# A change to a kernel

A Trainium2 kernel in Tile. Each change is traced through the code before it is run; then its result is given, and at the end why.

## The inputs

From the reference program:

~~~python
D_MODEL = 1024
BATCH = 1
SEQ = 2048
DEPTH = 1
CTX_LEN = 256
GRID_W = 64
EXPAND = 2
D_MIX = EXPAND * D_MODEL
D_S5 = D_MIX // 2
D_LRU = D_MIX - D_S5
S5_GROUP = 16
S5_GROUPS = D_S5 // S5_GROUP
S5_STATE = 64
LRU_HEADS = 16
LRU_HEAD_DIM = D_LRU // LRU_HEADS
LRU_C = 8.0
CONV_W = 4
CONV_PAD = (1, 2)
N_DIR = 2
EPS = 1e-6
kernel_name = "hybrid_s5_rglru_prefix_block"
~~~

The reference program's inputs, by name, type and shape:

~~~text
x: float32 [1, 2048, 1024]
c: float32 [1, 1024]
ctx: float32 [1, 256, 1024]
c_ctx: float32 [1024]
w_mod: float32 [1, 1024, 3072]
b_mod: float32 [1, 3072]
norm_g: float32 [1, 1024]
w_in: float32 [1, 1024, 4096]
s5_a_re: float32 [1, 2, 64, 64]
s5_a_im: float32 [1, 2, 64, 64]
s5_log_step: float32 [1, 2, 64]
s5_b_re: float32 [1, 2, 64, 64, 16]
s5_b_im: float32 [1, 2, 64, 64, 16]
s5_c_re: float32 [1, 2, 64, 16, 64]
s5_c_im: float32 [1, 2, 64, 16, 64]
s5_d: float32 [1, 1024]
s5_w_glu: float32 [1, 1024, 1024]
s5_b_glu: float32 [1, 1024]
lru_conv_w: float32 [1, 4, 1024]
lru_conv_b: float32 [1, 1024]
lru_w_a: float32 [1, 2, 16, 64, 64]
lru_b_a: float32 [1, 2, 1024]
lru_w_x: float32 [1, 2, 16, 64, 64]
lru_b_x: float32 [1, 2, 1024]
lru_lam: float32 [1, 2, 1024]
w_out: float32 [1, 2048, 1024]
final_g: float32 [1024]
~~~

## The kernel

This version passes the check below. Parts that the changes do not touch are left out, as marked.

~~~python
import math
from contextlib import ExitStack
from itertools import chain, islice
import concourse.bass as bass
import concourse.tile as tile
from concourse import mybir
from concourse.masks import make_identity
F32 = mybir.dt.float32
F32R = mybir.dt.float32r
AF = mybir.ActivationFunctionType
ALU = mybir.AluOpType
PSUM = bass.MemoryType.PSUM
DRAM = bass.MemoryType.DRAM
P = 128
D = 1024
KT = 8
L = 2048
LC = 256
ROWS = 32
EPS = 1e-6
G = 64
NCH = 144
T = 16
TWO_PI = 2.0 * math.pi
def merge(main, *sides):
    acc = [0.0] * len(sides)
    for _ in main:
        for i, (gen, rate) in enumerate(sides):
            acc[i] += rate
            while acc[i] >= 1.0:
                acc[i] -= 1.0
                next(gen, None)
def drain(gen):
    if gen is not None:
        for _ in gen:
            pass
class Block:
    def __init__(self, tc, ios):
        self.tc, self.nc = tc, tc.nc
        self.io = ios
    def constants(self, cp):
        nc, io = self.nc, self.io
        self.ident = cp.tile([P, P], F32, name="ident")
        make_identity(nc, self.ident)
        self.eps = cp.tile([P, 1], F32, name="eps")
        nc.vector.memset(self.eps, EPS)
        self.col = {}
    def columns(self, cp, tmp, rows, eng, silu=False):
        nc = self.nc
        n = sum(k for _, k in rows)
        st = tmp.tile([P, P], F32, tag="vst", bufs=2, name="vst")
        off = 0
# ... lines 53 to 57 left out
        ps = self.psT.tile([P, 512], F32, tag="t", name="psv")
# ... lines 59 to 61 left out
        off = 0
# ... lines 63 to 75 left out
    def lam_consts(self, cp, tmp):
# ... lines 77 to 79 left out
        ab, z, s, s2, acc, mx = (t(n) for n in ("lab", "lz", "ls", "ls2", "lacc", "lmx"))
# ... lines 81 to 85 left out
        v.reciprocal(out=s, in_=s)
# ... lines 87 to 92 left out
        v.tensor_mul(out=acc, in0=acc, in1=s)
        v.scalar_tensor_tensor(out=acc, in0=acc, scalar=2.0, in1=mx, op0=ALU.mult, op1=ALU.add)
        self.c8h = cp.tile([P, 16], F32, name="c8h")
        self.nc8 = cp.tile([P, 16], F32, name="nc8")
        v.tensor_scalar(out=self.c8h, in0=acc, scalar1=4.0, scalar2=None, op0=ALU.mult)
        v.tensor_scalar(out=self.nc8, in0=acc, scalar1=-8.0, scalar2=None, op0=ALU.mult)
    def adaln(self, cp, tmp):
        nc, v = self.nc, self.nc.vector
        wm = self.io["w_mod"].rearrange("o (k p) n -> p (o k) n", p=P)
        sc = self.cond = cp.tile([P, KT, 2], F32, name="cond")
        v.tensor_copy(out=sc[:, :, 0], in_=self.col["c"])
        v.tensor_copy(out=sc[:, :, 1], in_=self.col["c_ctx"])
# ... lines 105 to 107 left out
        for ch in range(9):
            row = None
            if ch < 8:
                w = tmp.tile([P, KT, 256], F32, tag="wmod", bufs=3, name="wmod")
                nc.sync.dma_start(out=w, in_=wm[:, :, ch * 256:(ch + 1) * 256])
                ps = self.psM.tile([P, 512], F32, tag="mm", name="psm")
                for k in range(KT):
                    nc.tensor.matmul(ps[0:2, :256], lhsT=sc[:, k, :], rhs=w[:, k, :], start=(k == 0), stop=(k == KT - 1))
                row = tmp.tile([2, 256], F32, tag="modrow", bufs=2, name="modrow")
                v.tensor_copy(out=row, in_=ps[0:2, :256])
            if prev is not None:
                for i in range(2):
                    nc.tensor.transpose(pm[:, 2 * ch - 2 + i, :], prev[:, i * P:(i + 1) * P], self.ident[0:2, 0:2])
            prev = row
            yield
        self.ga = cp.tile([P, 2, KT], F32, name="ga")
        self.sh = cp.tile([P, 2, KT], F32, name="sh")
        bm = self.col["b_mod"]
        for s in range(2):
            v.tensor_add(out=self.sh[:, s, :], in0=pm[:, 0:8, s], in1=bm[:, 0:8])
# ... lines 128 to 142 stand in the diff
                v.tensor_scalar(out=acc, in0=w, scalar1=c, scalar2=None, op0=ALU.mult)
            else:
                v.scalar_tensor_tensor(out=acc, in0=w, scalar=c, in1=acc, op0=ALU.mult, op1=ALU.add)
            yield
        for n in range(2):
# ... lines 148 to 155 stand in the diff
        xs = []
        rs = tmp.tile([P, 4], F32, tag="rs", bufs=3, name="rs")
        for i, src in enumerate(srcs):
            x = tmp.tile([P, D], F32, tag="xrow", bufs=10 if not act else 4, name="xrow")
            src(x)
            sq = tmp.tile([P, D], mybir.dt.bfloat16, tag="xf", bufs=2, name="sq")
            nc.scalar.activation(out=sq, in_=x, func=AF.Square, accum_out=rs[:, i:i + 1])
            xs.append(x)
        nc.scalar.activation(out=rs[:, :n], in_=rs[:, :n], func=AF.Sqrt, scale=1.0 / D, bias=self.eps)
        v.reciprocal(out=rs[:, :n], in_=rs[:, :n])
        for i, x in enumerate(xs):
            if act:
                nc.scalar.activation(out=x, in_=x, func=AF.Copy, scale=rs[:, i:i + 1])
            else:
                v.tensor_scalar(out=x, in0=x, scalar1=rs[:, i:i + 1], scalar2=None, op0=ALU.mult)
        yield
        w = n * P
        hi, lo = new()
        for k in range(KT):
# ... lines 175 to 177 left out
            xf = tmp.tile([P, 512], F32, tag="xf", bufs=2, name="xf")
            nc.scalar.activation(out=xf[:, :w], in_=ps[:, :w], func=AF.Identity, bias=self.sh[:, s, k:k + 1],
                                 scale=self.ga[:, s, k:k + 1])
            if act:
                nc.scalar.copy(out=hi[:, k, :w], in_=xf[:, :w])
            else:
                v.tensor_copy(out=hi[:, k, :w], in_=xf[:, :w])
            v.tensor_sub(out=lo[:, k, :w], in0=xf[:, :w], in1=hi[:, k, :w])
            if k % 4 == 3:
                yield
    def xrows(self, q, i):
        def load(t):
            xv = self.io["x"].rearrange("o (r c) d -> c (o r) d", c=64)
            self.nc.sync.dma_start(out=t, in_=xv[16 * q + 4 * i:16 * q + 4 * i + 4])
        return load
    def ctxrows(self, i):
        def load(t):
            self.nc.sync.dma_start(out=t, in_=self.io["ctx"][0, i * P:(i + 1) * P, :])
        return load
    def wload(self, src):
        raw = self.wp.tile([P, KT, P], F32, tag="wraw", bufs=2, name="wraw")
        self.nc.sync.dma_start(out=raw, in_=src)
        return raw
    def wsplit(self, raw, copy):
        lo = self.wp.tile([P, KT, P], F32R, tag="wlo", bufs=2, name="wlo")
        hi = self.wp.tile([P, KT, P], F32R, tag="whi", bufs=2, name="whi")
        copy(out=hi, in_=raw)
        self.nc.vector.tensor_sub(out=lo, in0=raw, in1=hi)
        return hi, lo
    def mm3(self, ps, whi, wlo, xhi, xlo, ks=range(KT)):
        nc = self.nc
        for k in ks:
            nc.tensor.matmul(ps, lhsT=whi(k), rhs=xhi(k), start=(k == 0), stop=False)
            nc.tensor.matmul(ps, lhsT=whi(k), rhs=xlo(k), start=False, stop=False)
            nc.tensor.matmul(ps, lhsT=wlo(k), rhs=xhi(k), start=False, stop=(k == KT - 1))
    def projections(self, half, kinds):
        nc = self.nc
        win = self.io["w_in"].rearrange("o (k p) n -> p (o k) n", p=P)
        base = {"u_s5": 0, "g_s5": D, "u_lru": 2 * D, "g_lru": 3 * D}
        def load(i):
            if i < len(blocks):
# ... lines 219 to 225 stand in the diff
            if group == ("g_s5",) and half:
                blocks += [("g_s5", b, [t]) for t in both for b in range(8)]
            else:
                blocks += [(kind, b, ["c"] + both if half == 0 and kind[0] == "u" else both)
                           for b in range(8) for kind in group]
        if half == 0:
            kind, n = kinds[0][0], int(2)
            blocks[:n] = [(kind, b, ["c", 0]) for b in range(n)] + [(kind, b, [1]) for b in range(n)]
        raw = load(0)
        w = split(raw, blocks[0][0])
        raw = load(1)
        for i, (kind, b, tiles) in enumerate(blocks):
# ... lines 238 to 245 stand in the diff
                ps = self.psM.tile([P, 512], F32, tag="mm", name="pp")
                for ks in (range(4), range(4, KT)):
                    self.mm3(ps[:, :n], lambda k: whi[:, k, :], lambda k: wlo[:, k, :],
                             lambda k: xh[:, k, :n], lambda k: xl[:, k, :n], ks)
                    if ks[0] == 0:
                        yield
                if kind in ("u_lru", "g_lru"):
                    o = self.stp.tile([P, 512], F32, tag="st2", bufs=2, name="ust")
                    if kind == "u_lru":
                        nc.scalar.copy(out=o[:, :n], in_=ps[:, :n])
                        pos = 0 if tl == "c" else LC + tl * 512
                        nc.scalar.dma_start(out=self.U[r, pos:pos + n], in_=o[:, :n])
                    else:
                        if half:
                            nc.scalar.activation(out=o, in_=ps, func=AF.Sigmoid)
                            nc.vector.tensor_mul(out=o, in0=ps, in1=o)
                        else:
                            nc.scalar.activation(out=o, in_=ps, func=AF.Silu)
# ... lines 264 to 272 stand in the diff
                    nc.scalar.activation(out=o.rearrange("p (j a r) -> p a j r", j=8, a=2),
                                         in_=ps.rearrange("p (a j r) -> p a j r", a=2, j=8), func=AF.Silu)
                    nc.scalar.dma_start(out=self.GS[tl, r].rearrange("d j c -> d (j c)"), in_=o)
                if tl == tiles[0] and i + 1 < len(blocks):
                    w = split(raw, blocks[i + 1][0])
# ... lines 278 to 297 stand in the diff
        tl_x = [(X0 + i * 512, 512) for i in range(4)]
# ... lines 299 to 316 stand in the diff
                v.scalar_tensor_tensor(out=xc, in0=ut[:, k:k + N], scalar=cw[:, k * 8 + b:k * 8 + b + 1],
                                       in1=xc, op0=ALU.mult, op1=ALU.add)
            return xc
        def gates(b, d, gw, xc, rr, gi):
            bias = [self.col[n][:, d * 8 + b:d * 8 + b + 1] for n in ("lru_b_a", "lru_b_x")]
            for o, n in [(0, X0)] + (tl_x if d == 0 else tl_x[::-1]):
                for w, dst in ((0, rr), (1, gi)):
                    pool, tag = ((self.psG, "g"), (self.psT, "t"))[w]
                    ps = pool.tile([P, 512], F32, tag=tag, name="pg")
                    nc.tensor.matmul(ps[:, :n], lhsT=gw[:, d, w, :], rhs=xc[:, o:o + n], start=True, stop=True)
                    nc.scalar.activation(out=dst[:, o:o + n], in_=ps[:, :n], func=AF.Sigmoid, bias=bias[w])
                yield
        def finish(b, aa, gi, tt):
            for d in range(2):
                v.scalar_tensor_tensor(out=tt[d], in0=aa[d], scalar=1.0, in1=tt[d], op0=ALU.add, op1=ALU.mult)
                v.tensor_mul(out=gi[d], in0=gi[d], in1=tt[d])
                yield
                f = (lambda t, s: t[:, s]) if d == 0 else (lambda t, s: t[:, s][:, ::-1])
                init = tt[d][:, LC - 1:LC] if d == 0 else tt[d][:, 0:1]
                v.tensor_tensor_scan(out=f(tt[d], c_), data0=f(aa[d], c_), data1=f(gi[d], c_), initial=0.0,
                                     op0=ALU.mult, op1=ALU.add)
                v.tensor_tensor_scan(out=f(tt[d], x_), data0=f(aa[d], x_), data1=f(gi[d], x_), initial=init,
                                     op0=ALU.mult, op1=ALU.add)
# ... lines 340 to 360 stand in the diff
                gi.append(big("gi", 3))
                for i, _ in enumerate(gates(b, d, gw, xc, rr[d], gi[d])):
                    if i % 2 == 0:
                        next(prev, None)
# ... lines 365 to 383 stand in the diff
        for _ in prev:
            yield
    def s5_params(self, sp, tmp):
        nc, v = self.nc, self.nc.vector
        S, B3 = [P, G], [P, G, T]
        tt = lambda n: tmp.tile(S, F32, tag="prm_" + n, bufs=1, name="prm_" + n)
        raw = {}
        for nm in ("s5_a_re", "s5_a_im"):
            st = tmp.tile([G, 2, 64], F32, tag="prm_st", bufs=2, name="prm_st")
            nc.sync.dma_start(out=st, in_=self.io[nm][0].rearrange("d g n -> g d n"))
            ps = self.psT.tile([P, 512], F32, tag="t", name="psp")
            nc.tensor.transpose(ps[:, :G], st.rearrange("g d n -> g (d n)"), self.ident[:G, :G])
            raw[nm] = tt(nm)
            v.tensor_copy(out=raw[nm], in_=ps[:, :G])
        step = tt("step")
        for d in range(2):
            nc.sync.dma_start(out=step[d * 64:(d + 1) * 64, :],
                              in_=self.io["s5_log_step"][0, d:d + 1, :].to_broadcast([64, G]))
        yield
        ar, ai = raw["s5_a_re"], raw["s5_a_im"]
        nc.scalar.activation(out=step, in_=step, func=AF.Exp)
        mag, th, k, sn, cs, t1 = tt("mag"), tt("th"), tt("k"), tt("sn"), tt("cs"), tt("t1")
        v.tensor_mul(out=mag, in0=ar, in1=step)
        nc.scalar.activation(out=mag, in_=mag, func=AF.Exp)
        v.tensor_mul(out=th, in0=ai, in1=step)
        MAGIC = 12582912.0
        v.tensor_scalar(out=k, in0=th, scalar1=1.0 / TWO_PI, scalar2=MAGIC, op0=ALU.mult, op1=ALU.add)
# ... lines 411 to 415 left out
        for c in (c1, c2, c3):
            v.scalar_tensor_tensor(out=th, in0=k, scalar=-c, in1=th, op0=ALU.mult, op1=ALU.add)
# ... lines 418 to 458 left out
        v.reciprocal(out=den, in_=den)
# ... lines 460 to 478 left out
        for nm, q, sign in (("s5_c_re", 0, 1.0), ("s5_c_im", 1, -1.0)):
            tv = self.CE[:, q].rearrange("p (a b) h -> p a (b h)", b=8)
            for half in range(2):
                st = self.stp.tile([P, 512], F32, tag="st2", bufs=2, name="cst").rearrange(
                    "p (a d n) -> p a d n", a=4, d=2)
                for d in range(2):
                    src = self.io[nm][0, d, half * 32:(half + 1) * 32].rearrange("(a b) h n -> (b h) a n", b=8)
# ... lines 486 to 506 left out
    def s5_tables(self, tp):
        nc, v = self.nc, self.nc.vector
        def product(o, sh, pR, pI, x, xsw):
            t = tp.tile(sh, F32, tag="ot", bufs=1, name="ot")
# ... lines 511 to 555 left out
        def store(gq, pk):
            kk = self.stp.tile([P, 512], F32, tag="st2", bufs=2, name="kk")
            nc.scalar.copy(out=kk[:, 0:240], in_=pk[1][:, 0:240])
            nc.scalar.copy(out=kk[:, 256:496], in_=pk[0][:, 16:256])
            k0 = kk[:, 240:256]
            v.scalar_tensor_tensor(out=k0, in0=self.dmask, scalar=self.dcol[:, gq:gq + 1], in1=pk[0][:, 0:16],
                                   op0=ALU.mult, op1=ALU.add)
            v.tensor_add(out=k0, in0=k0, in1=pk[1][:, 240:256])
            for q, n in ((0, 1), (1, 2), (3, 1)):
                r = 32 * q + q % 2 * 16
                nc.gpsimd.dma_start(out=self.KD[4 * gq + q:4 * gq + q + n].rearrange("g h l k -> (g h) (l k)"),
                                    in_=kk[r:r + 16 * n, 0:496])
        made, quads, done = {}, {}, None
        for gp in range(G // 2 + 4):
# ... lines 570 to 584 left out
    def s5_skip(self, cp, tmp):
        nc, v = self.nc, self.nc.vector
        st = tmp.tile([16, 4, 2, T], F32, name="dst")
        for e in range(2):
            nc.sync.dma_start(out=st[:, :, e], in_=self.flat("s5_d").rearrange("(a b h) -> a b h", b=4, h=T))
        ps = self.psT.tile([P, 512], F32, tag="t", name="psd")
# ... lines 591 to 596 left out
    def s5_inputs(self, gp, zt, hb):
        nc = self.nc
        for gl in range(32):
            g = hb * 32 + gl
            gi = gl % 2
# ... lines 602 to 608 left out
            ps = self.psM.tile([P, 512], F32, tag="mm", name="pw")
# ... lines 610 to 617 left out
            src = pw[:, :, 16:].rearrange("p c (q r) -> p c q r", q=4)
# ... lines 619 to 622 left out
    def load_u(self, gp, g):
        u = gp.tile([P, 2, 4, NCH], F32, tag="u", bufs=2, name="u")
        for kt in range(2):
            src = self.ZU[kt, g * 16:(g + 4) * 16].rearrange("(g h) j c -> (h j) g c", g=4)
            self.nc.sync.dma_start(out=u[:, kt], in_=src)
        return u
    def s5_scan(self, sp, zt, hb):
# ... lines 630 to 633 left out
        for s in range(NCH):
            cur, nxt = zt[:, :, :, s], zt[:, :, :, s + 1]
# ... lines 636 to 640 left out
    def s5_outputs(self, gp, go, zt, hb):
        nc = self.nc
        for gl in range(32):
            g = hb * 32 + gl
            gi = gl % 2
# ... lines 646 to 648 left out
            if gi == 0:
                e = gp.tile([P, 2, 2, T, T], F32, tag="t2", bufs=2, name="et")
                src = self.ED[g // 4].rearrange("p (c a) -> p c a", c=2)[:, :, g % 4 * 256:g % 4 * 256 + 512]
                nc.sync.dma_start(out=e.rearrange("p c g j h -> p c (g j h)"), in_=src)
                ps = self.psM.tile([P, 512], F32, tag="mm", name="py")
# ... lines 654 to 656 left out
            src = bass.AP(tensor=kd.tensor, offset=kd.offset, ap=[[31 * T, 16], [T, 8], [1, 24 * T]])
# ... lines 658 to 662 left out
            nc.scalar.copy(out=hv[64:128], in_=z[64:128][:, :, ::-1].rearrange("p c (r q) -> p c q r", q=4))
            for a in range(2):
                o = py[:, gi, a, :]
                ms = lambda t: t[:, a * 8:(a + 1) * 8, :].rearrange("p j h -> p (j h)")
                for i in range(2):
                    nc.tensor.matmul(o, lhsT=ms(m[:, i * 8:i * 8 + T]), rhs=u[:, i, 16:], start=(i == 0), stop=False)
                for i in range(2):
                    nc.tensor.matmul(o, lhsT=ms(e[:, i, gi]), rhs=h[:, i, :], start=False, stop=(i == 1))
            if gi == 1:
                y = self.stp.tile([P, 512], F32, tag="st2", bufs=2, name="y").rearrange("p (a n) -> p a n", a=4)
# ... lines 673 to 677 left out
    def whalf(self, pool, src, tag, out, n, gate=False, rp=None):
        nc = self.nc
        cs = slice(n * 512, (n + 1) * 512)
        w = pool.tile([P, 2, KT, 512], F32R, tag=tag, bufs=1, name=tag)
        hi, lo = w[:, 0], w[:, 1]
        out.append((hi, lo))
        def load(k):
            raw = (rp or self.stp).tile([P, 512], F32, tag="st2", bufs=2, name="wfraw")
            nc.sync.dma_start(out=raw, in_=src[k * P:(k + 1) * P, cs])
            return raw
        nxt = load(0)
        yield
        for k in range(KT):
            raw = nxt
            if k + 1 < KT:
                nxt = load(k + 1)
            if gate:
                nc.vector.tensor_mul(out=raw, in0=raw, in1=self.gt[:, cs])
            nc.scalar.copy(out=hi[:, k, :], in_=raw)
            nc.vector.tensor_sub(out=lo[:, k, :], in0=raw, in1=hi[:, k, :])
# ... lines 698 to 742 stand in the diff
                self.mm3(ps, lambda k: hi[:, k, :], lambda k: lo[:, k, :],
# ... lines 744 to 750 stand in the diff
        bg = self.col["s5_b_glu"]
        ZD = self.ZD.rearrange("(b p) j a c -> p b (j a c)", p=P)
        N = 256
        def load(jp):
            y = op.tile([P, KT, N], F32, tag="y3", bufs=3, name="y3")
            src = self.YT[:, :, jp].rearrange("(b g) h a c -> (g h) b (a c)", b=8)
            nc.sync.dma_start(out=y, in_=src)
            return y
        ys = {0: self.split(op, load(0))}
        raw = {1: load(1)}
        yield
        order = [(jp, c) for c in range(2) for jp in range(2)] + [(jp, c) for jp in range(2, 8) for c in range(2)]
        def store(jp, c):
            cs = slice(c * 4, c * 4 + 4)
            nc.scalar.dma_start(out=ZD[:, cs, jp * N:(jp + 1) * N], in_=ys[jp][0][:, cs, :])
        for i, (jp, c) in enumerate(order):
            y, yh, yl = ys[jp]
            ghi, glo = wg[c]
            for bl in range(4):
                b = c * 4 + bl
                if bl % 2 == 0:
                    gs = op.tile([P, 2, 4, 2, 32], F32, tag="gs", bufs=2, name="gs")
                    for e in range(2):
                        src = self.GS[:, (b + e) * P:(b + e + 1) * P, jp * 2:jp * 2 + 2, :]
                        nc.sync.dma_start(out=gs[:, e].rearrange("p q j c -> p q (j c)"),
                                          in_=src.rearrange("q p j c -> p q (j c)"))
                ps = self.psM.tile([P, 512], F32, tag="mm", name="pgl")
                bs = slice(bl * P, (bl + 1) * P)
                self.mm3(ps[:, :N], lambda k: ghi[:, k, bs], lambda k: glo[:, k, bs],
                         lambda k: yh[:, k, :], lambda k: yl[:, k, :])
                if bl == 3 and c == 1 and jp + 2 < 8:
                    raw[jp + 2] = load(jp + 2)
                sg = op.tile([P, N], F32, tag="sg", bufs=2, name="sg")
                nc.scalar.activation(out=sg, in_=ps[:, :N], func=AF.Sigmoid, bias=bg[:, b:b + 1])
# ... lines 785 to 787 left out
                if bl == 1 and i > 0:
                    store(*order[i - 1])
                if bl == 2 and i + 1 < len(order) and order[i + 1][0] not in ys:
                    ys[order[i + 1][0]] = self.split(op, raw[order[i + 1][0]])
                yield
        store(*order[-1])
    def split(self, op, y):
        yh = op.tile([P, KT, 256], F32R, tag="yh", bufs=2, name="yh")
        yl = op.tile([P, KT, 256], F32R, tag="yl", bufs=2, name="yl")
        for h in range(2):
            hs = slice(h * 4, h * 4 + 4)
            self.nc.scalar.copy(out=yh[:, hs], in_=y[:, hs])
            self.nc.vector.tensor_sub(out=yl[:, hs], in0=y[:, hs], in1=yh[:, hs])
        return y, yh, yl
    def tail(self, op, hp, ws):
        nc, v = self.nc, self.nc.vector
        fg = hp.tile([P, D], F32, name="fg")
        nc.sync.dma_start(out=fg, in_=self.flat("final_g").unsqueeze(0).to_broadcast([P, D]))
        out = self.io["out"].rearrange("o t d -> (o t) d")
        ZD = self.ZD.rearrange("(b p) j a c -> p b (j a c)", p=P)
        def load(jp):
            y = op.tile([P, KT, 256], F32, tag="y3", bufs=3, name="y3")
# ... lines 810 to 842 stand in the diff
        with ExitStack() as es:
            pool = lambda st, name, side="left", **k: st.enter_context(
                tc.tile_pool(name=name, bufs=k.pop("bufs", 1), **({} if "space" in k else {"side": side}), **k))
            dp = pool(es, "dram", space=DRAM)
            dt = lambda n, s: dp.tile(s, F32, name=n)
            self.U = dt("U", [D, LC + L])
            self.GL = dt("GL", [D, L])
            self.YL = dt("YL", [D, L])
            self.ZU = dt("ZU", [2, D, 8, NCH])
# ... lines 852 to 857 stand in the diff
            self.KD = dt("KD", [G, T, 31, T])
            self.psM = pool(es, "psM", bufs=4, space=PSUM)
            self.psG = pool(es, "psG", bufs=2, space=PSUM)
            self.psT = pool(es, "psT", bufs=2, space=PSUM)
            self.cp = cp = pool(es, "cp")
            eW = ExitStack()
            with ExitStack() as eP:
                self.wp = pool(eP, "wp", "right")
                self.stp = pool(eP, "stp", "right")
                self.xh = {}
                def new(pl, q):
                    def make():
                        n = LC if q == "c" else 512
                        t = pl().tile([P, 2, KT, n], F32R, tag=f"x{q}", bufs=1, name=f"x{q}")
# ... lines 872 to 875 left out
                with ExitStack() as eA, ExitStack() as eS:
                    xa = pool(eA, "xa")
                    sp = pool(eS, "sp", "right")
                    with ExitStack() as eX:
                        tx = pool(eX, "tx", "right")
                        x1 = {}
                        gens = [self.xhat(tx, new(lambda: xa, "c"), [self.ctxrows(i) for i in range(2)], 1, False),
                                self.xhat(tx, new(lambda: xa, 0), xrows(0), 0, False),
                                self.xhat(tx, new(lambda: x1["p"], 1), xrows(1), 0, False)]
                        with ExitStack() as eT, ExitStack() as eU:
                            tm = pool(eT, "tm")
                            tu = pool(eU, "tu", "right")
# ... lines 888 to 892 left out
                            for _ in range(9):
# ... lines 894 to 897 left out
                            drain(ad)
# ... lines 899 to 901 left out
                        drain(gens[0])
                        next(gens[1])
                        next(gens[2])
                        drain(gens[1])
                        drain(gens[2])
                        self.lam_consts(cp, tx)
                    def prepare():
                        self.spb = pool(eS, "spb", "right")
                        yield from par
                        with ExitStack() as eT:
                            yield from self.s5_tables(pool(eT, "tp", "right"))
                        eS.close()
                        self.xb = pool(eP, "xb", "right")
                        with ExitStack() as eT:
# ... lines 916 to 937 stand in the diff
                outs = [self.s5_outputs(gp, go, zts[h], h) for h in range(2)]
                wl, wg, ws = [], [], []
# ... lines 940 to 961 stand in the diff
                glu = self.glu(og, wg)
                next(glu)
                drain(side)
            wgp = pool(eW, "wgp", "right")
            wsp = pool(es, "wsp")
            drain(self.whalf(wgp, self.io["s5_w_glu"][0], "wg", wg, 1, rp=wsp))
            load = chain(*(self.whalf(wsp, wout[:D], f"ws{n}", ws, n, True, wsp) for n in range(2)))
            merge(glu, [load, 0.3])
            drain(load)
            eW.close()
            drain(self.tail(og, pool(es, "hp", "right"), ws))
_INS = ["x", "c", "ctx", "c_ctx", "w_mod", "b_mod", "norm_g", "w_in", "s5_a_re", "s5_a_im", "s5_log_step",
        "s5_b_re", "s5_b_im", "s5_c_re", "s5_c_im", "s5_d", "s5_w_glu", "s5_b_glu", "lru_conv_w", "lru_conv_b",
        "lru_w_a", "lru_b_a", "lru_w_x", "lru_b_x", "lru_lam", "w_out", "final_g"]
_OUTS = [((1, 2048, 1024), "float32")]
def kernel(**inputs):
# ... lines 978 to 980 left out
    from concourse import mybir as _mybir
    from concourse.bass_utils import run_bass_kernel_spmd as _run
    nc = _bacc.Bacc("TRN2", target_bir_lowering=False, num_devices=1)
    arrays, ios = {}, {}
    for name in _INS:
        a = _np.ascontiguousarray(inputs[name])
        arrays[f"in_{name}_dram"] = a
        ios[name] = nc.dram_tensor(f"in_{name}_dram", a.shape, _mybir.dt.from_np(a.dtype), kind="ExternalInput").ap()
    shape, dtype = _OUTS[0]
    ios["out"] = nc.dram_tensor("out_0_dram", shape, _mybir.dt.from_np(_np.dtype(dtype)), kind="ExternalOutput").ap()
# ... lines 991 to 994 left out
~~~

## The check

Each version is built for the chip and then run in the instruction-level simulator with its race detector on. The run must end, and the outputs must be finite and agree with the reference within bounds. A version can fail by a data race, a semaphore race, a deadlock, NaN or inf, wrong values, a read of memory that it has not written, or a refusal by the build. The simulator fills memory that was never written with NaN and refuses most reads of bytes that still belong to an earlier tile. Tile gives a tile its slot at its first write; tiles of one tag take their slots in the order in which the code first writes them, while other ready work may be reordered; a deadlock over slots is found when the kernel is built.

## Change 1, to the kernel above

~~~diff
--- before.py
+++ after.py
@@ -128,15 +128,14 @@
             v.tensor_add(out=self.ga[:, s, :], in0=pm[:, 8:16, s], in1=bm[:, 8:16])
             v.scalar_tensor_tensor(out=self.ga[:, s, :], in0=self.ga[:, s, :], scalar=1.0,
                                    in1=self.col["norm_g"], op0=ALU.add, op1=ALU.mult)
-    def gate_row(self, pool, tmp):
+    def gate_row(self, tmp):
         nc, v = self.nc, self.nc.vector
-        self.gt = pool.tile([P, D], F32, name="gt")
-        ones = tmp.tile([P, P], F32, name="ones")
-        acc = self.stp.tile([P, T, 80], F32, tag="st4", bufs=2, name="gacc").rearrange("p a b -> p (a b)")[:, :D]
+        gt, acc = (tmp.tile([P, D], F32, tag="xrow", bufs=4, name=n) for n in ("gt", "gacc"))
+        ones = tmp.tile([P, P], F32, tag="xf", bufs=2, name="ones")
         v.memset(ones, 1.0)
-        nc.sync.dma_start(out=self.gt, in_=self.io["b_mod"][0:1, 2 * D:3 * D].to_broadcast([P, D]))
+        nc.sync.dma_start(out=gt, in_=self.io["b_mod"][0:1, 2 * D:3 * D].to_broadcast([P, D]))
         for k in range(KT):
-            w = self.wp.tile([P, D], F32, tag="wraw", bufs=2, name="wgt")
+            w = tmp.tile([P, D], F32, tag="xrow", bufs=4, name="wgt")
             nc.sync.dma_start(out=w, in_=self.io["w_mod"][0, k * P:(k + 1) * P, 2 * D:3 * D])
             c = self.cond[:, k, 0:1]
             if k == 0:
@@ -148,8 +147,9 @@
             sl = slice(n * 512, (n + 1) * 512)
             ps = self.psT.tile([P, 512], F32, tag="t", name="psg")
             nc.tensor.matmul(ps, lhsT=ones, rhs=acc[:, sl], start=True, stop=True)
-            v.tensor_add(out=self.gt[:, sl], in0=ps, in1=self.gt[:, sl])
-            yield
+            v.tensor_add(out=gt[:, sl], in0=ps, in1=gt[:, sl])
+            yield
+        nc.scalar.dma_start(out=self.GT, in_=gt[0:1, :])
     def xhat(self, tmp, new, srcs, s, act):
         nc, v = self.nc, self.nc.vector
         n = len(srcs)
@@ -219,7 +219,8 @@
                 cs = base[blocks[i][0]] + blocks[i][1] * P
                 return self.wload(win[:, :, cs:cs + P])
         def split(raw, kind):
-            return self.wsplit(raw, nc.vector.tensor_copy if half and kind != "g_s5" else nc.scalar.copy)
+            with self.tc.high_priority(offset=250):
+                return self.wsplit(raw, nc.vector.tensor_copy if half and kind != "g_s5" else nc.scalar.copy)
         both = [2 * half, 2 * half + 1]
         blocks = []
         for group in kinds:
@@ -238,8 +239,7 @@
             whi, wlo = w
             r = slice(b * P, (b + 1) * P)
             if kind == "u_s5":
-                off = 16 if half == 0 else 0
-                st = self.stp.tile([P, T, 64 + off], F32, tag="st4", bufs=2, name="zst")
+                st = self.stp.tile([P, T, 64], F32, tag="st4", bufs=1, name="zst")
             for tl in tiles:
                 n = 256 if tl == "c" else 512
                 xh, xl = self.xh[tl]
@@ -264,9 +264,12 @@
                         nc.scalar.dma_start(out=self.GL[r, tl * 512:tl * 512 + 512], in_=o)
                 elif kind == "u_s5":
                     if tl == "c":
-                        nc.scalar.copy(out=st[:, ::-1, 0:16], in_=ps[:, :256].rearrange("p (c j) -> p j c", j=T))
+                        sc = self.stp.tile([P, T, 16], F32, tag="st2", bufs=2, name="zsc")
+                        nc.scalar.copy(out=sc[:, ::-1, :], in_=ps[:, :256].rearrange("p (c j) -> p j c", j=T))
+                        for kt in range(2):
+                            nc.sync.dma_start(out=self.ZU[kt, r, :, 0:16], in_=sc[:, kt * 8:kt * 8 + 8, :])
                     else:
-                        o = off + (tl % 2) * 32
+                        o = (tl % 2) * 32
                         nc.scalar.copy(out=st[:, ::-1, o:o + 32], in_=ps.rearrange("p (j r) -> p j r", j=T))
                 else:
                     o = self.stp.tile([P, 512], F32, tag="st2", bufs=2, name="gst")
@@ -278,20 +281,10 @@
                     raw = load(i + 2)
                 yield
             if kind == "u_s5":
-                cs = slice(80, NCH) if half else slice(0, 80)
+                cs = slice(80, NCH) if half else slice(16, 80)
                 for kt in range(2):
                     nc.sync.dma_start(out=self.ZU[kt, r, :, cs], in_=st[:, kt * 8:kt * 8 + 8, :])
-    def lru_weights(self, lp, b):
-        nc = self.nc
-        gw = lp.tile([P, 2, 2, P], F32, tag="gw", bufs=2, name="gw")
-        nc.gpsimd.memset(gw[0:64, :, :, 64:128], 0.0)
-        nc.gpsimd.memset(gw[64:128, :, :, 0:64], 0.0)
-        for w, name in enumerate(("lru_w_a", "lru_w_x")):
-            for e in range(2):
-                src = self.io[name][0, :, 2 * b + e].rearrange("d i j -> i d j")
-                nc.sync.dma_start(out=gw[e * 64:(e + 1) * 64, :, w, e * 64:(e + 1) * 64], in_=src)
-        return gw
-    def lru(self, lp):
+    def lru(self, lp, le):
         nc, v = self.nc, self.nc.vector
         X0 = LC + 3
         N = X0 + L
@@ -299,18 +292,27 @@
         cw, cb = self.col["lru_conv_w"], self.col["lru_conv_b"]
         c_, x_ = slice(0, LC), slice(X0, N)
         rows = lambda b: slice(b * P, (b + 1) * P)
-        big = lambda tag, n: lp.tile([P, N], F32, tag=tag, bufs=n, name=tag)
+        big = lambda tag, n, pool=lp: pool.tile([P, N], F32, tag=tag, bufs=n, name=tag)
+        def weights(b):
+            gw = le.tile([P, 2, 2, P], F32, tag="gw", bufs=2, name="gw")
+            nc.gpsimd.memset(gw[0:64, :, :, 64:128], 0.0)
+            nc.gpsimd.memset(gw[64:128, :, :, 0:64], 0.0)
+            for w, name in enumerate(("lru_w_a", "lru_w_x")):
+                for e in range(2):
+                    src = self.io[name][0, :, 2 * b + e].rearrange("d i j -> i d j")
+                    es = slice(e * 64, e * 64 + 64)
+                    nc.sync.dma_start(out=gw[es, :, w, es], in_=src)
+            return gw
         def load(b):
-            gw = self.lru_weights(lp, b)
-            ut = lp.tile([P, N + 3], F32, tag="ut", bufs=1, name="ut")
+            ut = le.tile([P, N + 3], F32, tag="ut", bufs=1, name="ut")
             nc.gpsimd.memset(ut[:, 0:1], 0.0)
             nc.gpsimd.memset(ut[:, LC + 1:LC + 4], 0.0)
             nc.gpsimd.memset(ut[:, N + 1:N + 3], 0.0)
             nc.sync.dma_start(out=ut[:, 1:1 + LC], in_=self.U[rows(b), 0:LC])
             nc.sync.dma_start(out=ut[:, X0 + 1:X0 + 1 + L], in_=self.U[rows(b), LC:])
-            return gw, ut
+            return ut
         def conv(b, ut):
-            xc = big("xc", 1)
+            xc = big("xc", 1, le)
             nc.scalar.activation(out=xc, in_=ut[:, 1:1 + N], func=AF.Identity, bias=cb[:, b:b + 1],
                                  scale=cw[:, 8 + b:9 + b])
             for k in (0, 2, 3):
@@ -340,21 +342,19 @@
                 yield
             v.tensor_add(out=tt[1][:, x_], in0=tt[1][:, x_], in1=tt[0][:, x_])
             yo = big("rr", 3)[:, :L].rearrange("p (j q r) -> p j q r", j=T, q=4)
-            for q in range(4):
-                g = lp.tile([P, 512], F32, tag="gl", bufs=1, name="gl")
-                nc.sync.dma_start(out=g, in_=self.GL[rows(b), q * 512:(q + 1) * 512])
-                v.tensor_mul(out=yo[:, :, q, :],
-                             in0=tt[1][:, X0 + q * 512:X0 + (q + 1) * 512].rearrange("p (j r) -> p j r", j=T),
-                             in1=g.rearrange("p (j r) -> p j r", j=T))
+            g = big("gi", 3)[:, :L]
+            nc.sync.dma_start(out=g, in_=self.GL[rows(b), :])
+            v.tensor_mul(out=yo, in0=tt[1][:, x_].rearrange("p (q j r) -> p j q r", q=4, j=T),
+                         in1=g.rearrange("p (q j r) -> p j q r", q=4, j=T))
             nc.gpsimd.dma_start(out=self.YL[rows(b), :], in_=yo.rearrange("p j q r -> p (j q r)"))
             yield
-        gw, ut = load(0)
-        xc = conv(0, ut)
+        gw = weights(0)
+        xc = conv(0, load(0))
         yield
         prev = iter(())
         for b in range(8):
             if b < 7:
-                gw2, ut = load(b + 1)
+                gw2, ut = weights(b + 1), load(b + 1)
             rr, gi, tt = [], [], []
             for d in range(2):
                 rr.append(big("rr", 3))
@@ -365,19 +365,23 @@
                     yield
             drain(prev)
             for d in range(2):
-                tt.append(big("tt", 2))
-                nc.scalar.activation(out=tt[d], in_=rr[d], func=AF.Tanh, scale=self.c8h[:, d * 8 + b:d * 8 + b + 1])
+                tt.append(big("tt", 3))
+                th = nc.scalar.activation(out=tt[d], in_=rr[d], func=AF.Tanh,
+                                          scale=self.c8h[:, d * 8 + b:d * 8 + b + 1])
             for d in range(2):
                 v.tensor_mul(out=gi[d], in0=gi[d], in1=xc)
             yield
-            for d in range(2):
-                nc.scalar.activation(out=rr[d], in_=rr[d], func=AF.Exp, scale=self.nc8[:, d * 8 + b:d * 8 + b + 1])
+            with self.tc.issue_after(th.ins):
+                for d in range(2):
+                    ex = nc.scalar.activation(out=rr[d], in_=rr[d], func=AF.Exp,
+                                              scale=self.nc8[:, d * 8 + b:d * 8 + b + 1])
             yield
             if b < 7:
                 gw, xc = gw2, conv(b + 1, ut)
             yield
-            for d in range(2):
-                nc.scalar.activation(out=tt[d], in_=tt[d], func=AF.Sqrt)
+            with self.tc.issue_after(ex.ins):
+                for d in range(2):
+                    nc.scalar.activation(out=tt[d], in_=tt[d], func=AF.Sqrt)
             yield
             yield
             prev = finish(b, rr, gi, tt)
@@ -698,45 +702,50 @@
             yield
     def tok_rows(self, ap, j):
         return ap.rearrange("(r q j) d -> j q r d", q=4, j=T)[j]
-    def out_lru(self, wl):
+    def out_lru(self, wl, hr):
         nc = self.nc
-        x = self.io["x"].rearrange("o t d -> (o t) d")
         def load(j):
             src = self.YL.rearrange("(b p) t -> p b t", p=P)[:, :, j * P:(j + 1) * P]
             raw = self.wload(src)
-            ht = self.stp.tile([P, T, 80], F32, tag="st4", bufs=2, name="hres").rearrange("p a b -> p (a b)")[:, :D]
-            nc.sync.dma_start(out=ht, in_=self.tok_rows(x, j))
+            if j % 2:
+                ht = self.stp.tile([P, T, 64], F32, tag="st4", bufs=1, name="hr1").rearrange("p a b -> p (a b)")
+            else:
+                ht = hr.tile([P, D], F32, tag="hr", bufs=1, name="hr0")
             return raw, ht
         def store(j, ht):
             nc.gpsimd.dma_start(out=self.HP[j], in_=ht)
-        split = lambda ld: (*self.wsplit(ld[0], nc.scalar.copy), ld[1])
+        def split(ld):
+            with self.tc.high_priority(offset=150):
+                return (*self.wsplit(ld[0], nc.scalar.copy), ld[1])
+        def put(ht):
+            return lambda cs, ps: nc.scalar.copy(out=ht[:, cs], in_=ps)
         first = [split(load(j)) for j in range(2)]
+        ld = load(2)
         yield
-        for n in range(2):
-            cs = slice(n * 512, (n + 1) * 512)
-            pss = [self.psM.tile([P, 512], F32, tag="mm", name="po") for _ in first]
-            for k in range(KT):
-                for (hi, lo, _), ps in zip(first, pss):
-                    self.mm3(ps, lambda k: hi[:, k, :], lambda k: lo[:, k, :],
-                             lambda k: wl[n][0][:, k, :], lambda k: wl[n][1][:, k, :], (k,))
-                yield
-            for (_, _, ht), ps in zip(first, pss):
-                nc.vector.tensor_add(out=ht[:, cs], in0=ps, in1=ht[:, cs])
-        for j in range(2):
-            store(j, first[j][2])
-        nxt = split(load(2))
+        pss = [self.psM.tile([P, 512], F32, tag="mm", name="po") for _ in first]
+        for k in range(KT):
+            for (hi, lo, _), ps in zip(first, pss):
+                self.mm3(ps, lambda k: hi[:, k, :], lambda k: lo[:, k, :],
+                         lambda k: wl[0][0][:, k, :], lambda k: wl[0][1][:, k, :], (k,))
+            yield
+        for (_, _, ht), ps in zip(first, pss):
+            put(ht)(slice(0, 512), ps)
+        for j, (hi, lo, ht) in enumerate(first):
+            yield from self.out_tile(hi, lo, wl, put(ht), (1,))
+            store(j, ht)
+            if j == 0:
+                nxt = split(ld)
         for j in range(2, T):
             hi, lo, ht = nxt
-            for i, _ in enumerate(self.out_tile(hi, lo, wl, ht)):
+            for i, _ in enumerate(self.out_tile(hi, lo, wl, put(ht))):
                 if i == 0 and j + 1 < T:
                     ld = load(j + 1)
                 if i == 2 and j + 1 < T:
                     nxt = split(ld)
                 yield
             store(j, ht)
-    def out_tile(self, hi, lo, w, ht):
-        v = self.nc.vector
-        for n in range(2):
+    def out_tile(self, hi, lo, w, put, halves=(0, 1)):
+        for n in halves:
             cs = slice(n * 512, (n + 1) * 512)
             ps = self.psM.tile([P, 512], F32, tag="mm", name="po")
             for ks in (range(4), range(4, KT)):
@@ -744,7 +753,7 @@
                          lambda k: w[n][0][:, k, :], lambda k: w[n][1][:, k, :], ks)
                 if ks[0] == 0:
                     yield
-            v.tensor_add(out=ht[:, cs], in0=ps, in1=ht[:, cs])
+            put(cs, ps)
             yield
     def glu(self, op, wg):
         nc, v = self.nc, self.nc.vector
@@ -810,33 +819,51 @@
             nc.sync.dma_start(out=y, in_=ZD[:, :, jp * 256:(jp + 1) * 256])
             return y
         pos = [jp + 8 * a for jp in range(8) for a in range(2)]
+        x = self.io["x"].rearrange("o t d -> (o t) d")
         def rows(j):
-            ht = hp.tile([P, D], F32, tag="ht", bufs=4, name="ht")
+            ht = hp.tile([P, D], F32, tag="ht", bufs=3, name="ht")
+            xt = hp.tile([P, D], F32, tag="xt", bufs=2, name="xt")
             nc.sync.dma_start(out=ht, in_=self.HP[pos[j]])
+            nc.sync.dma_start(out=xt, in_=self.tok_rows(x, pos[j]))
+            return ht, xt
+        def base(ht, xt):
+            v.tensor_mul(out=ht, in0=ht, in1=self.gt)
+            v.tensor_add(out=ht, in0=ht, in1=xt)
             return ht
         nxt = self.split(op, load(0))
         yn = load(1)
-        hts = [rows(0), rows(1)]
+        ht = base(*rows(0))
+        hts = [rows(1)]
         for jp in range(8):
             _, yh, yl = nxt
             for i in range(2):
                 j = jp * 2 + i
-                ht = hts.pop(0)
+                ss = hp.tile([P, 3], F32, tag="fss", bufs=2, name="fss")
+                ot = hp.tile([P, D], F32, tag="ot", bufs=2, name="ot")
+                def put(cs, ps):
+                    v.tensor_add(out=ht[:, cs], in0=ps, in1=ht[:, cs])
+                    n = cs.start // 512
+                    nc.scalar.activation(out=ot[:, cs], in_=ht[:, cs], func=AF.Square, accum_out=ss[:, n:n + 1])
                 cs = slice(i * P, (i + 1) * P)
-                drain(self.out_tile(yh[:, :, cs], yl[:, :, cs], ws, ht))
+                drain(self.out_tile(yh[:, :, cs], yl[:, :, cs], ws, put))
                 if i == 0 and jp < 7:
                     nxt = self.split(op, yn)
                 if i == 1 and jp < 6:
                     yn = load(jp + 2)
                 if j + 2 < T:
                     hts.append(rows(j + 2))
-                ot = hp.tile([P, D], F32, tag="ot", bufs=2, name="ot")
-                ss = hp.tile([P, 1], F32, tag="fss", bufs=2, name="fss")
-                nc.scalar.activation(out=ot, in_=ht, func=AF.Square, accum_out=ss)
-                nc.scalar.activation(out=ss, in_=ss, func=AF.Sqrt, scale=1.0 / D, bias=self.eps)
-                v.reciprocal(out=ss, in_=ss)
-                v.scalar_tensor_tensor(out=ot, in0=ht, scalar=ss, in1=fg, op0=ALU.mult, op1=ALU.mult)
-                nc.gpsimd.dma_start(out=self.tok_rows(out, pos[j]), in_=ot)
+                v.tensor_add(out=ss[:, 2:3], in0=ss[:, 0:1], in1=ss[:, 1:2])
+                nc.scalar.activation(out=ss[:, 2:3], in_=ss[:, 2:3], func=AF.Sqrt, scale=1.0 / D, bias=self.eps)
+                v.reciprocal(out=ss[:, 2:3], in_=ss[:, 2:3])
+                for n in range(2):
+                    cs = slice(n * 512, (n + 1) * 512)
+                    v.scalar_tensor_tensor(out=ot[:, cs], in0=ht[:, cs], scalar=ss[:, 2:3], in1=fg[:, cs],
+                                           op0=ALU.mult, op1=ALU.mult)
+                    if j == T - 1:
+                        nc.sync.dma_start(out=self.tok_rows(out, pos[j])[:, :, cs], in_=ot[:, cs])
+                if j < T - 1:
+                    nc.gpsimd.dma_start(out=self.tok_rows(out, pos[j]), in_=ot)
+                    ht = base(*hts.pop(0))
                 yield
     def build(self):
         tc, nc = self.tc, self.nc
@@ -852,6 +879,7 @@
             self.GS = dt("GS", [4, D, T, 32])
             self.YT = dt("YT", [G, T, 8, 2, P])
             self.ZD = dt("ZD", [D, 8, 2, P])
+            self.GT = dt("GT", [1, D])
             self.HP = dt("HP", [T, P, D])
             self.ED = dt("ED", [G // 4, P, 2048])
             self.WD = dt("WD", [G, P, 512])
@@ -916,22 +944,22 @@
                             tx = pool(eT, "tx2", "right")
                             for q in (2, 3):
                                 yield from self.xhat(tx, new(lambda: self.xb, q), xrows(q), 0, True)
+                            yield from self.gate_row(tx)
                     side = prepare()
-                    merge(self.projections(0, (("u_lru",), ("u_s5",), ("g_lru",), ("g_s5",))), [side, 0.5])
+                    merge(self.projections(0, (("u_lru",), ("u_s5",), ("g_lru",), ("g_s5",))), [side, 0.55])
                     drain(side)
-                fp = pool(es, "fp")
                 proj = self.projections(1, (("u_lru", "g_lru"), ("u_s5",), ("g_s5",)))
                 with ExitStack() as eL:
-                    lp = pool(eL, "lp")
-                    lru = self.lru(lp)
-                    gate = self.gate_row(fp, lp)
-                    merge(islice(proj, 12), [gate, 1.2])
-                    drain(gate)
-                    merge(islice(proj, 92), [lru, 1.7])
+                    lru = self.lru(pool(eL, "lp"), pool(eL, "le"))
+                    drain(islice(proj, 8))
+                    merge(islice(proj, 100), [lru, 1.5])
                     drain(lru)
+                fp = pool(es, "fp")
+                self.gt = fp.tile([P, D], F32, name="gt")
                 zp0 = pool(es, "zp0")
                 e3 = ExitStack()
-                gp, zp1, go = pool(e3, "gp"), pool(e3, "zp1"), pool(e3, "go")
+                hr = pool(eP, "hr", "right")
+                gp, zp1, go = pool(e3, "gp", "right"), pool(e3, "zp1"), pool(e3, "go")
                 zts = [zp.tile([P, 2, 32, NCH + 1], F32, tag=f"z{i}", name=f"z{i}") for i, zp in enumerate((zp0, zp1))]
                 sin = [self.s5_inputs(gp, zts[h], h) for h in range(2)]
                 scans = [self.s5_scan(gp, zts[h], h) for h in range(2)]
@@ -940,22 +968,23 @@
                 wout = self.io["w_out"][0]
                 merge(islice(proj, 8), [sin[0], 4.0])
                 drain(sin[0])
-                load = self.whalf(self.xb, wout[D:], "x2", wl, 0, True)
+                load = self.whalf(self.xb, wout[D:], "x2", wl, 0)
                 merge(proj, [sin[1], 2.0], [scans[0], 6.0], [load, 0.7])
                 merge(sin[1], [load, 0.5], [scans[0], 2.0])
                 drain(load)
-                side = self.out_lru(wl)
+                side = self.out_lru(wl, hr)
                 next(side)
-                load = self.whalf(self.xb, wout[D:], "x3", wl, 1, True)
+                load = self.whalf(self.xb, wout[D:], "x3", wl, 1)
                 next(load)
-                for _ in range(16):
+                for _ in range(12):
                     next(load, None)
                     next(side)
                 merge(scans[0], [scans[1], 0.9], [side, 0.28])
                 merge(outs[0], [scans[1], 3.0], [side, 0.5])
                 merge(scans[1], [side, 0.2])
+                nc.sync.dma_start(out=self.gt, in_=self.GT.to_broadcast([P, D]))
                 load = self.whalf(zp0, self.io["s5_w_glu"][0], "z0", wg, 0)
-                merge(outs[1], [side, 0.7], [load, 0.3])
+                merge(outs[1], [side, 0.6], [load, 0.3])
                 drain(load)
                 e3.close()
                 og = pool(es, "og")
~~~

### Trace

1. Hunks in diff order.
   - `gate_row(tmp)`: `gt`, `gacc` and `wgt` move to tag `xrow` (4 slots), `ones` to `xf`. The result goes to new DRAM tile `GT`.
   - `projections.split`: wrapped in `high_priority`.
   - u_s5: `st` becomes `[P,16,64]`, tag `st4`, 1 slot. The context part goes through `zsc` (tag `st2`) to `ZU[...,0:16]`.
   - `lru(lp, le)`: weights, `ut` and `xc` in `le`. The GL load becomes one `gi` tile; `tt` has 3 slots; `issue_after` on Tanh, Exp, Sqrt.
   - `out_lru`, `out_tile`: `put` callback, `hr`/`st4` rows, no gate and no residual.
   - `tail`: `base` applies gate and residual; tags `ht` 3, `xt` 2, `fss` `[P,3]`.
   - `build`: pools move, and the merge counts become `drain(islice(proj, 8))` and `merge(islice(proj, 100), [lru, 1.5])`.

2. `gate_row` slots. First writes run gt, w0, acc (its k=0 `tensor_scalar` reads w0), w1, w2. Could w2 block with gt and acc held? Two slots remain, w0 is freed by the k=0 read and w1 by the k=1 read, so the eight loads alternate. `ones` at 512 B fits the `xf` slot of 2048 B. `gt[0:1, :]` is one row; the ones matmul makes all rows equal, so one row suffices. The call sits inside `eT`, where `tx` is open. Closed.

3. u_s5 indices. Half 0: tl=0 fills columns 0:32 and tl=1 fills 32:64, so all 64 are written, and `slice(16, 80)` is 64 wide. Half 1: tl=2 at 0, tl=3 at 32, into 80:144. `sc` is `[P,16,16]`, written whole by one copy, and two DMAs send 8 rows each to columns 0:16. Together columns 0:144 are covered. With one `st4` slot the next block's first copy into `st` waits for both DMAs, which come before it in code. Closed.

4. Pool totals. The lru stage gains one `tt` (2307·4 = 9228 B) and loses `gl` 2048, `ones` 512, `fp` 4096 and 6144 from `st4`, so it shrinks. In the tail, `hp` holds fg 4096, ht 12288, xt 8192, ot 8192 and fss about 64 padded: 32832 B. It stands where `wgp` (2·8·512·4 = 32768 B) stood during glu, next to the same fp, zp0, og and wsp. The visible tail sum is fp 4096 + zp0 37120 + og 63488 + wsp 69632 + hp 32832 = 207168 B, against about 212,800 B (the Trainium skill's SBUF page gives about 208 KiB usable). The roughly 5,600 B left must hold `cp`, whose visible tiles are far smaller; parts of `cp` and `og` are left out. The glu stage of the earlier version reached 207104 B with the same `cp`, so the difference is 64 B. No fault is shown.

5. `lru` start: who writes `U` before each read? Half 1 uses kinds `("u_lru", "g_lru")` first, with `for b in range(8) for kind in group`, so the blocks are u0, g0, u1, g1, and so on. In half 1 each has `both` = [2, 3]. Each tile yields twice: at `if ks[0] == 0: yield` and at the end of the `for tl` body. A block is four steps. The write `self.U[r, pos:pos + n]` of a tile is emitted on its second step.
   - Steps 1-4: u0. Steps 5-8: g0.
   - Step 10: u1 tile 2 writes `U[128:256, 1280:1792]`.
   - Step 12: u1 tile 3 writes `U[128:256, 1792:2304]`.

6. Run of the two drivers. `drain(islice(proj, 8))` takes steps 1-8.
   - Merge trip 1: proj step 9; acc = 1.5; one `next(lru)`, which runs `gw = weights(0)`, `xc = conv(0, load(0))` and yields. `load(0)` reads rows 0:128, whose tiles 2 and 3 were written by step 4; the context and tiles 0, 1 came in half 0. Good.
   - Merge trip 2: proj step 10; acc = 0.5 + 1.5 = 2.0; two `next(lru)`. The first of them enters `for b in range(8)` with b=0 and runs `gw2, ut = weights(b + 1), load(b + 1)`, thus `load(1)`.
   
   `load(1)` emits `nc.sync.dma_start(out=ut[:, X0 + 1:X0 + 1 + L], in_=self.U[rows(b), LC:])` for rows 128:256, columns 256:2304. At this point step 12 has not run.

7. Does anything else fill `U[128:256, 1792:2304]` earlier? Half 0 gives u_lru tiles `["c", 0, 1]`; the special reordering `[(kind, b, ["c", 0])] + [(kind, b, [1])]` also stops at tile 1, position 256+512 to 1280. Tile 3 exists only in half 1. `U` is a DRAM tile allocated once in `dram`, and no memset touches it. Could the scheduler put the write first? The dependency comes from trace order: the read is traced before the write, so the later write is a write after read and waits for it. Priority cannot turn this into read after write. The suspicion stands.

8. Comparison with the old counts: 12 steps were taken before lru, and the second lru resume came at proj step 14 (rate 1.7: trip 1 gives one, trip 2 one more at acc 2.4). That was past step 12. The new counts reach `load(1)` at step 10, two steps early, so 512 columns of 128 rows are read before their writer. The values go through `conv(1, ut)` into the gates and the scan of block 1.

9. Later trips of that loop. b=1 loads block 2 after the remaining yields of b=0: the gates alone give five yields per direction, then several more, so about 16 resumes or 11 proj steps pass. u2 ends at step 20, and `load(2)` falls near step 21, so only block 1 is plainly early.

10. The other places, briefly. `g = big("gi", 3)` is filled from `GL`; `finish` of block 0 runs during block 1, after g0's steps 5-8. The `issue_after` edges run Tanh, Exp, Sqrt on ScalarE in code order, with no back edge. In `out_lru`, the twelve resumes meet `wl[1]` first at the ninth, when the loader has traced k=0 to 7. Stores of `hr0` and `hr1` precede their next first writes. `split(ld)` follows the last read of tile 0's `whi`. In `tail`, `HP*gt + x` plus gated `ws` gives the same sum, and the two accumulator columns of `fss` are written before the add. `self.gt` is filled from `GT` before `whalf(..., True)` and `tail`. None adds a fault.

11. Weighing: the early `load(1)` is fixed by trace counts, so it occurs on every schedule. It should be met while lru runs, before any output. The bytes come from DRAM never written, NaN in the simulator, so the alternative report is NaN on the way; the first event is the read itself. Forecast: failure by a read of unwritten memory in `U[128:256, 1792:2304]`.

Verdict before the run: it reads memory that it has not written, or goes out of bounds (chance of passing: 4 in 100).

### Result

The version produced NaN or inf.

~~~text
NonfiniteError: U_57 has 65536 nan elements, 25%
~~~

## Trying a fix

Step 6 found it. `load(1)` reads 128 × 2048 = 262144 elements of `U`; tile 3's missing 128 × 512 are the message's 65536, or 25%. `drain(islice(proj, 8))` sets it off. A repair must trace step 12 before `load(1)`, keeping the total of 108.

~~~diff
--- before.py
+++ after.py
@@ -952,6 +952,6 @@
                 with ExitStack() as eL:
                     lru = self.lru(pool(eL, "lp"), pool(eL, "le"))
-                    drain(islice(proj, 8))
-                    merge(islice(proj, 100), [lru, 1.5])
+                    drain(islice(proj, 12))
+                    merge(islice(proj, 96), [lru, 1.5])
                     drain(lru)
                 fp = pool(es, "fp")
~~~

With fifteen yields per block, `load(b + 1)` is traced at projection step 14 + 10b, and its last writer at 12 + 8b, so all seven loads follow their writers. The total stays 12 + 96 = 108, leaving later stages at their old places, and no pool grows. What remains is a second fault hidden behind the NaN read, in the `HP` and `GT` path or the tail; none shows in the printed lines. Chance of passing: 90 in 100.

The patched version passed the check.

The pass confirms step 6's fault. The patch cures it by giving block 1's load its writers, and gives up the overlap of projection steps 9 to 12 with `lru`. "keeping the total of 108" is a choice, not something a repair must do: the kernel before the change passed with 12 + 92 = 104. The patched version was not run on a chip.

## Why change 1 failed

The deciding rule comes from the code and Tile's dependency tracking: a read traced before a write does not wait for it; the write waits for the read.

What protected these lines before was the order of the drivers: the earlier kernel ran 12 projection steps, merged with `gate`, before `lru` was first resumed.

A chip would be harmed too (not run): the code shows block 1 would take whatever bytes DRAM held there.

The trace in hindsight. The forecast named the right fault but not the report the run gave: the result is NaN or inf, the alternative report that step 11 named, and not the read of unwritten memory that the verdict chose. Steps 5 to 7 decided it and hold.

Step 9 miscounts: "about 16 resumes" and "`load(2)` falls near step 21". Iteration b=0 has ten gate yields and five more, 15 in all; `load(2)` comes at resume 17, trip 12, step 20. Its conclusion holds, with no margin: u2's last write is also at step 20, and `proj` goes first. Step 8 miscounts too: at acc 2.4 trip 2 gives two resumes, not one more; the first of them is the second in all, so its step 14 for `load(1)` stands.

Step 4 rested on omitted parts of `cp` and `og`; the pass of the patched version, which leaves the pools alone, supports its finding of no space fault, and step 10's finding of no further fault.

To carry over. When a change alters the step counts, yields or rates by which one generator feeds another through a tile, in DRAM or on the chip, count the trip at which each consumer load is traced and compare it with the step that traces the producer's last write, for every block and not only the first.
